# A change to a kernel

A Trainium2 kernel in raw Bass. Each change is traced through the code before it is run; then its result is given, and at the end why.

## The inputs

From the reference program:

~~~python
D_MODEL = 1024
BATCH = 1
SEQ = 512
DEPTH = 2
PLE_DIM = 256
EPS = 1e-6
BLOCK = 128
SB_HEADS = 8
SB_DIM = 64
SB_WIDTH = SB_HEADS * SB_DIM
HG_HEADS = 4
HG_DK = 128
HG_DV = 128
HG_QK = HG_HEADS * HG_DK
HG_V = HG_HEADS * HG_DV
HG_CHUNK = 64
AB_SPLITS = [SB_WIDTH] * 3 + [HG_QK] * 2 + [HG_V] * 2
AB_IN = sum(AB_SPLITS)
AB_OUT = SB_WIDTH + HG_V
SW_HEADS = 16
SW_KV_HEADS = 4
SW_DIM = 64
SW_GROUP = SW_HEADS // SW_KV_HEADS
WINDOW = 128
C_IN = (SW_HEADS + 2 * SW_KV_HEADS) * SW_DIM
C_OUT = SW_HEADS * SW_DIM
N_BUCKETS = 32
MAX_DISTANCE = 128
D_FF = 2816
CONV_W = 3
N_EVEN = (DEPTH + 1) // 2
N_ODD = DEPTH // 2
DEPTH_2 = 1
CHUNK = 64
Q_BLOCK = 128
DIFF_HEADS = 8
DIFF_DH = 64
DIFF_W = DIFF_HEADS * 2 * DIFF_DH
CH_HEADS = 8
CH_DH = 64
CH_W = CH_HEADS * CH_DH
CH_LEFT = 8
REL_CLIP = 128
PEER_HEADS = 8
PEER_NKEYS = 128
PEER_NEXP = PEER_NKEYS * PEER_NKEYS
PEER_DKEY = 128
PEER_TOPK = 16
PEER_BLOCK = 128
IN_COLS = sum(IN_SIZES)
_drawn_inputs = setup_inputs
def setup_inputs(seed=0):
    out = dict(first_inputs(seed))
    for name, value in second_inputs(seed + 1).items():
        if name != "x":
            out[name + "_2"] = value
    return out
def setup_inputs(seed=0):
    import zlib
    import numpy as np
    out = dict(_drawn_inputs(seed))
    spreads = {}
    factors = {'mix_norm': 3.307,
     'hg_out_norm': 5.742,
     'q_norm': 8.0,
     'k_norm': 8.0,
     'sinks': 8.0,
     'ffn_norm': 3.113,
     'ffn_conv_b': 3.078,
     'ple_norm': 8.0,
     'norm1_w_2': 6.333,
     'b_gate_2': 8.0,
     'diff_lq1_2': 8.0,
     'diff_lk1_2': 5.402,
     'diff_lq2_2': 4.599,
     'diff_lk2_2': 3.41,
     'diff_subln_w_2': 8.0,
     'chunk_rel_bias_2': 8.0,
     'norm2_w_2': 8.0,
     'peer_wq_2': 6.434,
     'peer_keys_2': 6.447,
     'peer_u_2': 7.09,
     'peer_v_2': 6.433,
     'final_norm_w_2': 2.782}
    for name, (base, spread) in spreads.items():
        noise = np.random.default_rng([zlib.crc32(name.encode()), seed]).standard_normal(out[name].shape)
        drawn = base * np.exp(spread * noise) if base else spread * noise
        out[name] = __import__('jax').numpy.asarray(drawn.astype(out[name].dtype))
    for name, factor in factors.items():
        out[name] = (out[name] * factor).astype(out[name].dtype)
    return out
~~~

## The kernel

This version passes the check below. Parts that the changes do not touch are left out, as marked.

~~~python
import math
from contextlib import ExitStack, contextmanager
import numpy as np
import concourse.bass as bass
import concourse.mybir as mybir
F32 = mybir.dt.float32
F32R = mybir.dt.float32r
U32 = mybir.dt.uint32
I32 = mybir.dt.int32
ACT = mybir.ActivationFunctionType
ALU = mybir.AluOpType
AX = mybir.AxisListType
P = 128
TOKENS = 512
BLOCKS = TOKENS // P
DENSE_BLOCKS = BLOCKS - 1
DENSE = DENSE_BLOCKS * P
D_MODEL = 1024
D_TILES = D_MODEL // P
EPS = 1e-6
RING = 2
UNROLL = 4
SLOT_TILES = 16
SLOT = SLOT_TILES * P
PIECES = 4
PIECE_TILES = SLOT_TILES // PIECES
PIECE = SLOT // PIECES
SB_HEADS, SB_DIM = 8, 64
HG_HEADS = 4
SW_HEADS, SW_KV = 16, 4
BUCKETS, WINDOW, MAX_DISTANCE = 32, 128, 128
FF_TILES = 2816 // P
CONV = 3
PLE_TILES = 2
DIFF_HEADS = 8
CH_HEADS, REL_CLIP = 8, 128
PEER_HEADS, PEER_KEYS, TOPK = 8, 128, 16
# ... lines 38 to 41 left out
BUCKET_ROWS = 2 * WINDOW + P - 1
# ... lines 43 to 102 left out
def cut(ap, start, size):
    return ap[:, bass.ds(start, size)]
def after(signals):
    return signals + 1
def over_slots(eng, first, count, step):
    rounds = count // UNROLL if count >= 2 * UNROLL else 0
    if rounds:
        with eng.Fori(0, rounds) as r:
            for j in range(UNROLL):
                step(j, r * UNROLL + j, (first + j) % RING, r * (UNROLL // RING) + (first + j) // RING)
    for j in range(UNROLL * rounds, count):
        step(j % UNROLL, j, (first + j) % RING, (first + j) // RING)
# ... lines 115 to 119 left out
def split_product(k, out, left, right, start, stop):
    for n, (a, b) in enumerate(((0, 0), (1, 0), (0, 1))):
# ... lines 122 to 126 left out
class Core:
    def __init__(self, nc, ctx, dram):
        self.nc, self.ctx, self.dram = nc, ctx, dram
        self.period = None
        self.h = self.sbuf("residual", [P, D_TILES * TOKENS])
        self.raw = self.sbuf("weights_raw", [P, RING * SLOT])
        self.ring = ctx.enter_context(nc.sbuf_tensor("weights_split", [P, RING * 2 * SLOT], F32R))
        self.arena = nc.sbuf_base
        assert self.arena % 32 == 0
        self.pointer, self.named = SMALL_AT + 512, 0
        self.consts, self.columns = self.take(CONST_N), self.take(COLUMN_N)
# ... lines 138 to 144 stand in the diff
        self.meetings = self.sem("meetings")
        self.held = self.sem("held")
        self.filled = self.sem("dense_filled")
        self.freed = {"vector": self.sem("dense_freed_vector"), "scalar": self.sem("dense_freed_scalar")}
        self.x_high, self.x_low, self.squared, self.summed, self.inverted = (
            self.sem(s) for s in ("operand_high", "operand_low", "squared", "squares_summed", "norm_inverted"))
        self.fills, self.frees, self.users, self.next_bank = 0, {"vector": 0, "scalar": 0}, {}, 0
        self.counts, self.kept = {}, {}
# ... lines 153 to 158 left out
        before = self.pointer
# ... lines 160 to 171 left out
        before = self.counts.get(name, 0)
        self.counts[name] = before + count
        return before
    def sem(self, name):
        if self.period is None:
            return self.ctx.enter_context(self.nc.semaphore(name))
        self.period_sems.append(self.period.enter_context(self.nc.semaphore(name)))
        return self.period_sems[-1]
    def lasting(self, name):
        if name not in self.kept:
            self.kept[name] = self.ctx.enter_context(self.nc.semaphore(name))
        return self.kept[name]
    def sem_from_one(self, name):
        self.from_one.append(self.sem(name))
        return self.from_one[-1]
    def plan(self, periods):
        stages, before = [], []
        for make in periods:
# ... lines 190 to 192 left out
            made = make()
# ... lines 194 to 201 left out
    def opening(cleared, from_one):
        def tensor(pe):
            for sem in cleared:
                pe.sem_clear(sem)
            for sem in from_one:
                pe.sem_inc(sem, 1)
# ... lines 208 to 230 left out
    def slot_begins(self, pe, place, turn):
        pe.wait_ge(self.weights_ready[place], turn * PIECES + PIECES)
    def piece_begins(self, pe, place, turn, piece):
        pe.wait_ge(self.weights_ready[place], turn * PIECES + piece + 1)
    def release_previous(self, matmul, place):
        matmul.then_inc(self.weights_used[(place - 1) % RING], 1)
class Bank:
    def __init__(self, k, engine, event=None, index=None):
# ... lines 239 to 243 left out
        self.before = k.users.get(index)
# ... lines 245 to 259 left out
        self.memory, self.before, self.free = k.banks[:, index, :], k.users.get(index), free
# ... lines 261 to 297 left out
class Norm:
# ... lines 299 to 301 left out
        self.rstd, self.token_deviation, self.token_rstd = common.rstd, common.token_deviation, common.token_rstd
# ... lines 303 to 311 left out
    def scalar_tile(self, act, n):
        k = self.k
        h = cut(k.h, n * 512, 512)
        k.nc.scalar.activation(self.out.high(n), h, ACT.Copy, scale=k.column(self.gain, n)).then_inc(k.x_high, 1)
# ... lines 316 to 342 left out
    def scalar_root(self, act):
        k = self.k
        self.sum_bank.await_filled(act)
        k.nc.scalar.activation(self.deviation, self.sum_bank.memory, ACT.Sqrt, bias=k.const("eps"),
                               scale=1.0 / D_MODEL).then_inc(k.freed["scalar"], 1)
        if self.by_token:
            self.token_bank.await_filled(act)
            k.nc.scalar.activation(self.token_deviation, self.token_bank.memory[:, 0:BLOCKS], ACT.Sqrt,
                                   bias=k.const("eps"), scale=1.0 / D_MODEL).then_inc(k.freed["scalar"], 1)
    def vector_invert(self, dve):
        k = self.k
        self.sum_bank.await_read(dve)
        k.nc.vector.reciprocal(self.rstd, self.deviation).then_inc(k.inverted, 1)
# ... lines 356 to 362 left out
        self.rstd = k.take(512)
# ... lines 364 to 367 left out
def load_embedding(k, layer, common):
    def scalar(act):
        act.dma_start(common.embedding.rearrange("p (c t) -> p c t", c=PLE_TILES),
                      k.dram["p"][layer]).then_inc(common.embedding_in, 16)
    return Stage(scalar=scalar, meet=False)
def first_norm(k, normed, await_columns, await_input, await_consts):
# ... lines 374 to 379 left out
    def scalar(act):
# ... lines 381 to 384 left out
        for n in range(D_TILES):
            await_input(act, n)
            a.activation(normed.out.high(n), tile(n), ACT.Copy, scale=k.column(normed.gain, n)).then_inc(k.x_high, 1)
# ... lines 388 to 405 left out
def normed_heads(k, normed, tiles, evacuate, parts, width, value_of, meet=False):
    source = normed.out
    first = k.take_tiles(tiles * D_TILES)
    banks = [Bank(k, "vector") for _ in range(2)]
# ... lines 410 to 415 left out
    def tensor(pe):
# ... lines 417 to 421 left out
        for part in range(parts):
            for k0 in range(0, D_TILES, group):
# ... lines 424 to 427 left out
                for b in range(BLOCKS):
                    if k0 == 0:
                        value_banks[part][b].await_free(pe)
# ... lines 431 to 443 left out
    def scalar(act):
        normed.scalar_root(act)
        for part in range(parts):
            for b in range(BLOCKS):
                value_banks[part][b].await_filled(act)
                k.nc.scalar.activation(value_of(part, b), value_banks[part][b].memory[:, 0:width], ACT.Copy,
                                       scale=normed.token_rstd[:, b:b + 1]).then_inc(k.freed["scalar"], 1)
    stage = Stage(tensor, vector, scalar, meet)
    stage.banks, stage.last_value = banks, value_banks[-1][-1]
# ... lines 453 to 455 left out
    banks = [Bank(k, "vector") for _ in range(D_TILES)]
# ... lines 457 to 474 left out
def feed_forward(k, layer, common, normed, after_norm):
# ... lines 476 to 479 left out
    scaled, tapped, convolved, silu_done, multiplied = (
        k.lasting("ffn_" + s) for s in ("scaled", "tapped", "convolved", "silu", "multiplied"))
    pairs_before = layer * FF_TILES
    banks = []
# ... lines 484 to 495 left out
    def vector(dve):
        v = k.nc.vector
        def scale(s):
            for half in range(2):
                bank = banks[s][half]
                bank.await_filled(dve)
                v.tensor_tensor(bank.memory, bank.memory, normed.rstd, ALU.mult).then_inc(scaled, 1)
        def convolve(s):
            for half in range(2):
                y, bank = raw[s % 2][half], banks[s][half].memory
                dve.wait_ge(tapped, 2 * pairs_before + 2 * s + half + 1)
                dve.wait_ge(scaled, 2 * pairs_before + 2 * s + half + 1)
# ... lines 508 to 535 left out
    def scalar(act):
        a = k.nc.scalar
        normed.scalar_root(act)
        def tap(s):
            for half in range(2):
                act.wait_ge(scaled, 2 * pairs_before + 2 * s + half + 1)
                if s >= 2:
                    act.wait_ge(multiplied, pairs_before + s - 1)
                a.activation(raw[s % 2][half], banks[s][half].memory, ACT.Identity,
                             bias=k.column(bias, s + half * FF_TILES),
                             scale=k.column(taps, s + (4 * FF_TILES + half * FF_TILES))).then_inc(tapped, 1)
# ... lines 547 to 549 left out
        def high(s):
            act.wait_ge(multiplied, pairs_before + s + 1)
            a.activation(act_in.high(s), banks[s][1].memory, ACT.Copy).then_inc(k.x_high, 1)
# ... lines 553 to 561 left out
def layer_embedding(k, layer, common, normed, after_norm):
    source = common.embedding
    split = Operand(k, k.take(2 * PLE_TILES * TOKENS, F32R), PLE_TILES)
    scaled, gated, mixed = (k.lasting("ple_" + s) for s in ("scaled", "gated", "mixed"))
    before = layer * D_TILES
# ... lines 567 to 569 left out
    banks = []
# ... lines 571 to 586 left out
    def vector(dve):
        v = k.nc.vector
        for n in range(PLE_TILES):
            dve.wait_ge(k.x_high, split.made_before + n + 1)
# ... lines 591 to 593 left out
        for n in range(D_TILES):
            gate, embedding = banks[n]
            gate.await_filled(dve)
            v.tensor_tensor(gate.memory, gate.memory, normed.rstd, ALU.mult).then_inc(scaled, 1)
# ... lines 598 to 607 left out
    def scalar(act):
        a = k.nc.scalar
        act.wait_ge(common.embedding_in, 16 * (layer + 1))
        for n in range(PLE_TILES):
            a.activation(split.high(n), cut(source, n * 512, 512), ACT.Copy).then_inc(k.x_high, 1)
        normed.scalar_root(act)
        for n in range(D_TILES):
            gate, embedding = banks[n]
            act.wait_ge(scaled, before + n + 1)
# ... lines 617 to 635 left out
        self.bank = Bank(self.k, "vector")
# ... lines 637 to 673 left out
def opening_layer(k, common, hn, after_norm):
# ... lines 675 to 684 left out
    with k.scope(at=X_AT):
        values_b, values_a = units(BLOCKS), units(BLOCKS)
        part, softplus, behind_0, behind_1, odd_queries = (k.take(n) for n in (1280, 1280, 256, 128, 512))
# ... lines 688 to 718 left out
    made = [Bank(k, "vector") for _ in range(3)]
# ... lines 720 to 773 left out
    def split(ap, m):
        v = ap.rearrange("p (n m) -> p n m", m=2 * m)
        return v[:, :, 0:m], v[:, :, m:2 * m]
# ... lines 777 to 1173 left out
    def scalar(act):
# ... lines 1175 to 1231 left out
        def evacuate_values(part, out):
            for b in range(BLOCKS):
                value_banks[part][b].await_filled(act)
                a.activation(out[b], value_banks[part][b].memory, ACT.Copy,
                             scale=normed.token_rstd[:, b:b + 1]).then_inc(k.freed["scalar"], 1)
# ... lines 1237 to 1295 left out
def window_layer(k, common, normed, after_norm):
# ... lines 1297 to 1323 left out
    made, sums, value_banks = [Bank(k, "vector") for _ in range(2)], [], []
# ... lines 1325 to 1491 left out
    def vector(dve):
# ... lines 1493 to 1528 left out
        def invert_half(i, half):
            dve.wait_ge(rooted, i - 1)
            part = cut(deviation, half * 256, 256)
            v.reciprocal(part, part).then_inc(inverted, 1)
        def late_keys(half):
            part = cut(first_deviation[1], half * 256, 256)
# ... lines 1535 to 1589 left out
    def scalar(act):
        a = k.nc.scalar
        def load_table(i):
            act.dma_start(cut(table, 2 * i * BAND, 2 * BAND).rearrange("p (h n) -> p h n", h=2)[:, :, 0:2 * P],
                          skewed(k.dram["window_rows"][2 * i:2 * i + 2], 2, BUCKET_ROWS, 256)).then_inc(table_in[min(i, 2)], 16)
        def opening_square(n):
            made[n].await_read(act)
            a.activation(first_squares[n], first_raw[n], ACT.Square).then_inc(squared, 1)
        def opening_root(n):
            sums[n].await_filled(act)
            a.activation(first_deviation[n], sums[n].memory, ACT.Sqrt, bias=k.const("eps"),
                         scale=1.0 / 64 if n < 2 else 1.0).then_inc(k.freed["scalar"], 1)
        def opening_value(b):
            value_banks[b].await_filled(act)
            a.activation(cut(values, b * 256, 256), value_banks[b].memory[:, 0:256], ACT.Copy,
                         scale=normed.token_rstd[:, b:b + 1]).then_inc(k.freed["scalar"], 1)
        def copy_keys(j):
            for half in range(2):
# ... lines 1608 to 1610 left out
                a.activation(cut(key_pairs[to, :], at, 512), cut(key_pairs[of, :], at, 512), ACT.Copy).then_inc(keys_copied, 1)
# ... lines 1612 to 1615 left out
        def copy(t):
# ... lines 1617 to 1620 left out
            a.activation(halves(turned[t % 3], t), halves(turn_banks[use % 2].memory, t), ACT.Copy).then_inc(copied, 1)
# ... lines 1622 to 1629 left out
        def high(i):
            act.wait_ge(attended, 4 * i + 4)
            a.activation(mixed.high(i), out_banks[i % 2].memory, ACT.Copy).then_inc(k.x_high, 1)
# ... lines 1633 to 1669 left out
def branches(k, common, normed, after_norm):
# ... lines 1671 to 1725 left out
    for t in range(LAST + 1):
# ... lines 1727 to 1730 left out
        if t >= 8 and t % 4 == 0:
            group = t // 4 - 2
            turn_uses[group] = len(turn_free)
            made = out_d.made_before + group + 1 if group < 8 else out_c.made_before + group - 8 + 1
# ... lines 1735 to 1869 left out
    def vector(dve):
# ... lines 1871 to 1894 left out
        def biased_scores(t, f):
# ... lines 1896 to 1900 left out
            v.tensor_tensor_reduce(out=buffer(t, f), in0=score_banks[f].memory[:, 0:(t % 4 + 1) * P], in1=bias_of(t, f),
                                   scale=1.0, scalar=3e38, op0=ALU.add, op1=ALU.min,
# ... lines 1903 to 1913 left out
        def evacuate_dense(n):
            out, scale = dense_place(n)
# ... lines 1916 to 1977 left out
        for n in range(D_TILES):
# ... lines 1979 to 1981 left out
            v.tensor_tensor(gate.memory, gate.memory, common.rstd, ALU.mult).then_inc(scaled_c, 1)
# ... lines 1983 to 2001 left out
    def scalar(act):
        a = k.nc.scalar
        def make_bias(head):
            if head >= 2:
                act.wait_ge(biased, 8 * (head - 1))
            a.activation(bias[head % 2], k.const("distance"), ACT.Copy,
                         scale=cut(k.const("slopes"), head, 1)).then_inc(bias_made, 1)
# ... lines 2009 to 2020 left out
        def copy(t, f):
# ... lines 2022 to 2026 left out
            a.activation(turned[number % 3][:, 0:w], turn_banks[use % 2].memory[:, 0:w], ACT.Copy).then_inc(copied, 1)
# ... lines 2028 to 2034 left out
        def high(group):
            operand, n = (out_d, group) if group < 8 else (out_c, group - 8)
            act.wait_ge(turned_up, turn_uses[group] + 1)
            a.activation(operand.high(n), turn_banks[turn_uses[group] % 2].memory, ACT.Copy,
                         scale=k.column("subln", 0) if group < 8 else 1.0).then_inc(k.x_high, 1)
        def merged_high_tile(n):
            act.wait_ge(merge_made, n + 1)
            a.activation(merged.high(n), last[n][2].memory, ACT.Copy).then_inc(k.x_high, 1)
# ... lines 2043 to 2079 left out
            after_norm.scalar_tile(act, n)
    def whole(pe):
        heads_first.tensor(pe)
        tensor(pe)
    return [Stage(whole, vector, scalar, meet=False)]
def expert_layer(k, common, normed):
    SLOTS, UNITS = PEER_KEYS // 2, 2 * PEER_KEYS
    BATCH, DEPTH, PORTION, GROUP, GROUPS_KEPT = 4, 4, 32, 4, 3
# ... lines 2088 to 2097 stand in the diff
                 (PEER_KEYS + SPARSE_END, 2 * DOTS)]
        if unit <= marks[0][0]:
            return 0
        for (u0, c0), (u1, c1) in zip(marks, marks[1:]):
            if unit <= u1:
                return c0 + (c1 - c0) * (unit - u0) // (u1 - u0)
        return marks[-1][1]
    def share(total, n, count):
# ... lines 2106 to 2122 left out
    with k.scope(at=X_AT):
        staging = [k.take(PEER_KEYS * PORTION) for _ in range(2)]
    with k.scope(at=scratch_at):
        hots = [k.take(2 * BATCH * P) for _ in range(DEPTH)]
        expert_f, expert, share_of, hid, applied = (k.take(P) for _ in range(5))
        result_sums, deviation, rstd, spare = k.take(2 * BLOCKS), k.take(2 * BLOCKS), k.take(BLOCKS), k.take(8)
# ... lines 2129 to 2143 left out
    with k.scope(at=HN_AT):
        gain_row, results = k.take(D_MODEL), [k.take(D_MODEL) for _ in range(2)]
# ... lines 2146 to 2155 left out
    APPLIED = LATE + list(range(len(gathered) - 4, len(gathered)))
# ... lines 2157 to 2164 left out
        half = cut(hn.memory, side * D_TILES * TOKENS, D_TILES * TOKENS)
# ... lines 2166 to 2180 left out
    uses, before = [], []
    for i, home in enumerate(homes):
        uses.append(homes[:i + 1].count(home))
        before.append(max([j for j in range(i) if homes[j] == home], default=None))
    (keys_in, normalised, scored, copied, order, exp_in, exp_out, chosen_ready, turned_up, emptied, activated, hot,
     weighted, made, matrix_copied, iota_placed, multiplied, high_made, ready, used, out_filled, gain_in, result_summed,
     result_sized, result_rooted, result_inverted, result_made, unit_begun, unit_high, residual_turned, residual_kept,
     tokens_turned, indexed, eaten, weighed, applied_made, scaled) = (k.lasting("experts_" + s) for s in (
         "keys_in", "normalised", "scored", "scores_copied", "order", "to_exp", "exped", "chosen", "turned", "emptied",
         "activated", "hot", "weighted", "made", "matrix_copied", "iota_placed", "multiplied", "high_made", "ready",
# ... lines 2191 to 2196 stand in the diff
    results_out = [k.lasting(f"experts_results_out_{n}") for n in range(2)]
    row_in = [k.lasting(f"experts_row_in_{n}") for n in range(len(gathered))]
    query_first = k.take_tiles(8 * D_TILES)
    query_banks = []
    for n in range(D_TILES):
        query_banks.append(Bank(k, "vector"))
        if n == 1:
            normed.reserve_sums()
# ... lines 2205 to 2211 left out
    hidden_banks = [Bank(k, None, (activated, n + 1), index=3 + n % 3) for n in range(PEER_KEYS)]
    token_banks = [Held(k, 6 + n, (eaten, DOTS)) for n in range(2)]
    tokens = k.banks[:, 6:8, :].rearrange("p b n -> p (b n)")
    out_banks = [Held(k, n, None) for n in range(2 * DENSE_BLOCKS)]
    matrix_after = {n: list(share(batches, n - MATRIX_FIRST, MATRIX_COUNT))
                    for n in range(MATRIX_FIRST, MATRIX_FIRST + MATRIX_COUNT)}
    def unit_place(unit):
        slot = first_slot + unit // 2
        return slot % RING, slot // RING
    def by_vector(unit):
        return unit >= PEER_KEYS and unit % 2 == 1
    def halves(unit):
        place, half = unit_place(unit)[0], unit % 2 * D_MODEL
        raw = cut(k.raw, place * SLOT + half, D_MODEL)
        high = cut(k.ring, place * 2 * SLOT + half, D_MODEL)
        low = cut(k.ring, (place * 2 + 1) * SLOT + half, D_MODEL)
        return raw, high, low
    def unit_begins(pe, unit):
        place, turn = unit_place(unit)
        pe.wait_ge(k.weights_ready[place], turn * PIECES + (unit % 2 + 1) * PIECES // 2)
# ... lines 2232 to 2239 left out
        place, j = group % GROUPS_KEPT, keys_of(group)
# ... lines 2241 to 2244 left out
        place, j, c = group % GROUPS_KEPT, keys_of(group), portions - 1
# ... lines 2246 to 2248 left out
        place, slot = group % GROUPS_KEPT, keys_of(group) // 2
# ... lines 2250 to 2252 left out
    def first_groups(sp, slot):
        if slot == first_slot + SLOTS:
            sp.wait_ge(stored[0], 16 * (portions // 2))
            sp.wait_ge(stored[1], 16 * (portions // 2 - 1))
            load_gates(sp, 0, portions - 1)
            sp.wait_ge(matrix_copied, batches)
            load_last_portion(sp, 0)
        if slot == first_slot + SLOTS + 1:
            load_gates(sp, 1, portions - 1)
            load_last_portion(sp, 1)
            for p in range(2):
                sp.wait_ge(hidden_written[p], 16)
            load_hidden(sp, 1)
        if slot == first_slot + SLOTS + 3:
            sp.wait_ge(stored[1], 16 * (portions // 2))
            for place in range(2):
                sp.wait_ge(group_in[place], first_loads[place])
            load_gates(sp, 2, portions)
            for p in range(2):
                sp.wait_ge(hidden_written[p], 32)
            load_hidden(sp, 2)
        at = slot - first_slot - SLOTS
        if at >= 4 and at % 2 == 0 and at // 2 + 1 < PEER_KEYS // GROUP:
            group = at // 2 + 1
            sp.wait_ge(multiplied, GROUP * (group - GROUPS_KEPT + 1))
            if group == GROUPS_KEPT:
                sp.wait_ge(group_in[1], first_loads[1])
            load_gates(sp, group, portions)
            for p in range(2):
                sp.wait_ge(hidden_written[p], 16 * ((PEER_KEYS - GROUP) // 4))
# ... lines 2283 to 2285 left out
    def tensor(pe):
# ... lines 2287 to 2340 left out
        def matrix(g):
            if by_scalar(g):
                pe.wait_ge(scaled, BATCH * sum(by_scalar(n) for n in range(g + 1)))
# ... lines 2344 to 2347 left out
            else:
                pe.wait_ge(emptied, 3 * DENSE_BLOCKS)
# ... lines 2350 to 2353 left out
            last.then_inc(made, 1)
# ... lines 2355 to 2400 left out
        for b in range(DENSE_BLOCKS):
            for half in range(2):
# ... lines 2403 to 2406 left out
                last.then_inc(out_filled, 1)
    def sparse(dve, i):
# ... lines 2409 to 2417 left out
        else:
            if j == 0:
                dve.wait_ge(weighed, 1)
# ... lines 2421 to 2425 left out
    def vector(dve):
# ... lines 2427 to 2511 left out
        def one_hot(g):
            if g >= DEPTH:
                dve.wait_ge(made, g - DEPTH + 1)
# ... lines 2515 to 2546 left out
        def value_low(unit):
            raw, high, low = halves(unit)
            place, turn = unit_place(unit)
            dve.wait_ge(k.weights_ready[place], turn * PIECES + PIECES // 2)
            dve.wait_ge(unit_high, unit + 1)
            v.tensor_tensor(low, raw, high.bitcast(F32), ALU.subtract).then_inc(k.weights_ready[place], PIECES // 2)
        normed.vector_invert(dve)
        for n in range(D_TILES):
            query_banks[n].await_filled(dve)
            v.tensor_tensor(queries.rearrange("p (b h t) -> p h b t", b=BLOCKS, h=PEER_HEADS)[:, n],
                            by_block(query_banks[n].memory), by_block(common.rstd), ALU.mult).then_inc(k.freed["vector"], 1)
# ... lines 2558 to 2564 left out
        dve.wait_ge(emptied, 3 * DENSE_BLOCKS)
        dve.wait_ge(iota_placed, 2)
        for g in range(batches):
            one_hot(g)
            consume(len(share(IN_MATRIX, g, batches)))
            if not by_scalar(g):
                weigh_rows(g)
        consume(BEFORE_GATES)
        for e in range(PEER_KEYS):
            gate(e)
            if e:
                gated_low(e - 1)
                if by_vector(PEER_KEYS + e - 1):
                    value_low(PEER_KEYS + e - 1)
            consume(max(0, planned(PEER_KEYS + e + 1) - sparse_done[0]))
        gated_low(PEER_KEYS - 1)
        if by_vector(UNITS - 1):
# ... lines 2582 to 2594 stand in the diff
                v.scalar_tensor_tensor(out=results[n % 2][:, half * 512:(half + 1) * 512],
                                       in0=k.banks[:, 2 * b + half, :], scalar=rstd[:, n:n + 1],
                                       in1=gain_row[:, half * 512:(half + 1) * 512], op0=ALU.mult,
                                       op1=ALU.mult).then_inc(result_made, 1)
    def scalar(act):
        a = k.nc.scalar
        def unit_split(unit):
            place, turn = unit_place(unit)
            raw, high, _ = halves(unit)
            act.wait_ge(k.raw_in[place], 16 * turn + 16)
            if unit < 2 * RING:
                act.wait_ge(k.weights_used[place], turn + 1)
            else:
                act.wait_ge(unit_begun, unit - 2 * RING + 1)
            a.activation(high, raw, ACT.Copy).then_inc(unit_high, 1)
        def copy_scores(r, s):
# ... lines 2611 to 2613 left out
            for n in range(2):
                a.activation(scores[0][:, (2 * s + n) * 512:(2 * s + n + 1) * 512], score_banks[n].memory,
                             ACT.Copy).then_inc(copied, 1)
        def keep_residual():
            act.wait_ge(residual_turned, 1)
            act.wait_ge(k.x_low, hn.made_before + D_TILES)
            for n in range(2):
                a.activation(residual[:, n * 512:(n + 1) * 512], token_banks[n].memory, ACT.Copy).then_inc(residual_kept, 1)
        def activate(n):
# ... lines 2623 to 2628 left out
            if n % 2 and n < PEER_KEYS - GROUP:
                act.wait_ge(activated, n + 1)
                act.dma_start(k.dram["hidden"][n // 2], buffer).then_inc(hidden_written[n // 2 % 2], 16)
        def empty_choices(r):
            b = ORDER[r]
            act.wait_ge(turned_up, r)
            for n in range(3):
                a.activation(cut(turned, n * DENSE + b * P, P), score_banks[0].memory[:, n * P:(n + 1) * P],
                             ACT.Copy).then_inc(emptied, 1)
        def copy_matrix(g):
# ... lines 2639 to 2642 left out
            act.wait_ge(made, g + 1)
            at = g % per_portion * BATCH
            a.activation(by_key[:, :, at:at + BATCH],
                         score_banks[g % 2].memory.rearrange("p (n t) -> p n t", t=BATCH),
                         ACT.Copy).then_inc(matrix_copied, 1)
            if g % per_portion == per_portion - 1:
                act.wait_ge(matrix_copied, g + 1)
                act.dma_start(k.dram["routing"][portion].rearrange("p j t -> p (j t)"),
                              staging[portion % 2]).then_inc(stored[portion % 2], 16)
        def scale_rows(g):
            act.wait_ge(hot, g + 1)
            for t in range(BATCH):
                row = cut(hots[g % DEPTH], t * P, P)
                a.activation(row, row, ACT.Copy, scale=cut(turned, 2 * DENSE + g * BATCH + t, 1)).then_inc(scaled, 1)
        act.dma_start(key_table, k.dram["peer_keys"]).then_inc(keys_in, 16)
        normed.scalar_root(act)
        for n in range(D_TILES):
            act.wait_ge(normalised, n + 1)
            a.activation(hn_tile(0, n), by_block(common.work[n % 2]), ACT.Copy).then_inc(k.x_high, 1)
            if n == 5:
                unit_split(0)
                unit_split(1)
# ... lines 2665 to 2667 left out
        unit_split(2)
        unit_split(3)
        for n in range(PEER_KEYS):
            for r in range(1, BLOCKS):
                if n in (SCORE_AT[r], SCORE_AT[r] + 1):
                    copy_scores(r, n - SCORE_AT[r])
                if n == TURN_AT[r]:
                    empty_choices(r)
                    if r == BLOCKS - 1:
                        a.activation(iota, k.const("iota"), ACT.Copy).then_inc(iota_placed, 1)
                        act.wait_ge(emptied, 3 * DENSE_BLOCKS)
                        a.activation(shares, cut(turned, 2 * DENSE, DENSE), ACT.Copy).then_inc(iota_placed, 1)
            for r in range(BLOCKS):
                if n == EXP_AT[r]:
                    act.wait_ge(exp_in, r + 1)
                    a.activation(exped_s, shifted, ACT.Exp).then_inc(exp_out, 1)
# ... lines 2684 to 2690 stand in the diff
                    scale_rows(g)
        for p in range(2):
            act.wait_ge(hidden_written[p], 16 * ((PEER_KEYS - GROUP) // 4))
        for e in range(PEER_KEYS):
            if e == 0:
                act.wait_ge(eaten, max(i for i in range(DOTS) if homes[i] in ASKED[len(ALWAYS):]) + 1)
            if e == 2:
                act.wait_ge(eaten, DOTS)
                a.activation(applied, hid, ACT.Gelu).then_inc(weighed, 1)
            if e == SPARSE_END:
                act.wait_ge(eaten, max(i for i in range(2 * DOTS) if homes[i] > LATE[-1]) + 1)
                act.dma_start(gain_row, k.dram["final_row"]).then_inc(gain_in, 16)
            act.wait_ge(multiplied, e + 1)
# ... lines 2704 to 2713 stand in the diff
                else:
                    act.wait_ge(out_filled, 2 * b + half + 1)
                a.activation(squares[half], k.banks[:, 2 * b + half, :], ACT.Square,
                             accum_out=result_sums[:, 2 * n + half:2 * n + half + 1]).then_inc(result_summed, 1)
            act.wait_ge(result_sized, n + 1)
            a.activation(deviation[:, BLOCKS + n:BLOCKS + n + 1], deviation[:, n:n + 1], ACT.Sqrt, bias=k.const("eps"),
# ... lines 2720 to 2730 stand in the diff
        issued = [0]
        def fetch(i):
            home = homes[i]
            if i == 0:
                pool.wait_ge(indexed, 1)
            if uses[i] == 1:
                if home == 2 or home in ASKED[len(ALWAYS):]:
                    pool.wait_ge(scored, 2 if home == 2 else 2 * (home - len(ALWAYS)) + 4)
# ... lines 2739 to 2744 left out
            table = k.dram["peer_u"] if i < DOTS else k.dram["peer_v"]
# ... lines 2746 to 2749 left out
        def make_low(unit, n):
            raw, high, low = halves(unit)
            k.nc.gpsimd.tensor_tensor(cut(low, n * PIECE, PIECE), cut(raw, n * PIECE, PIECE),
                                      cut(high, n * PIECE, PIECE).bitcast(F32),
                                      ALU.subtract).then_inc(k.weights_ready[unit_place(unit)[0]], 1)
        for unit in range(UNITS):
            if not by_vector(unit):
                pool.wait_ge(unit_high, unit + 1)
                k.hold(pool)
                for n in range(PIECES // 2):
                    make_low(unit, n)
            if unit < PEER_KEYS:
                ahead = 4 if unit < 32 else 5 if unit < 54 else 6
                goal = planned(unit - 3) + ahead if unit > 20 else 0
            else:
                goal = min(2 * DOTS, planned(unit) + 8)
            if unit < PEER_KEYS + 3:
# ... lines 2767 to 2778 left out
def load_inputs(k):
# ... lines 2780 to 2784 left out
    def load_part(eng, n):
        at, count = PARTS[n]
        eng.dma_start(cut(k.h, at * 512, count * 512), cut(k.dram["x"], at * 512, count * 512)).then_inc(x_in[n], 16)
    def load(act):
        act.dma_start(cut(k.columns, gain_at, gain_width), cut(k.dram["columns"], gain_at, gain_width)).then_inc(gain_in, 16)
        load_part(act, 0)
    def load_constants(sp):
        sp.dma_start(cut(k.columns, rest, COLUMN_N - rest), cut(k.dram["columns"], rest, COLUMN_N - rest)).then_inc(columns_in, 16)
        sp.dma_start(k.consts[:, :], k.dram["consts"]).then_inc(consts_in, 16)
    def await_columns(act):
        act.wait_ge(gain_in, 16)
    def await_tile(act, n):
        for part, (at, _) in enumerate(PARTS):
            if at == n:
                act.wait_ge(x_in[part], 16)
# ... lines 2800 to 2802 left out
    k.load_part, k.load_constants = load_part, load_constants
    return load, await_columns, await_tile, await_consts
def program(nc, dram):
    ctx = ExitStack()
    with ctx:
        k = Core(nc, ctx, dram)
# ... lines 2809 to 2828 left out
        def run(eng, which):
            met = 0
            for stage in stages:
                part = {"tensor": stage.tensor, "vector": stage.vector, "scalar": stage.scalar}[which]
                if part:
                    part(eng)
# ... lines 2835 to 2838 left out
        block = ctx.enter_context(nc.Block())
        @block.sync
        def _(sp):
            def load(place, slot, turn):
                if turn is not None:
                    sp.wait_ge(k.weights_ready[place], turn * PIECES)
                sp.dma_start(k.raw[:, place * SLOT:(place + 1) * SLOT],
                             dram["weights"][bass.ds(slot, 1)].rearrange("s p n -> (s p) n")
# ... lines 2847 to 2856 stand in the diff
            k.load_late(sp)
            values_first = k.hidden_first + PEER_KEYS // 2
            with sp.Fori(1, values_first // RING) as turn:
                for place in range(RING):
                    load(place, turn * RING + place, turn)
# ... lines 2862 to 2876 stand in the diff
                def make_high(n):
                    k.nc.gpsimd.tensor_scalar(cut(high, n * PIECE, PIECE), cut(raw, n * PIECE, PIECE), 1.0, 1.0,
                                              ALU.mult, ALU.mult).then_inc(k.high_made, 1)
                def make_low(n):
                    pool.wait_ge(k.high_made, turn * (RING * PIECES) + (place * PIECES + n + 1))
# ... lines 2882 to 2896 stand in the diff
            k.expert_pool(pool)
        @block.tensor
        def _(pe):
            for place in range(RING - 1):
                pe.sem_inc(k.weights_used[place], 1)
            run(pe, "tensor")
        @block.vector
        def _(dve):
# ... lines 2905 to 2920 left out
        both = [feature(w, t).reshape(D_TILES, t, P, P) for w, t in ((gate, D_TILES), (mix, PLE_TILES))]
        return np.concatenate(both, axis=1).reshape(-1, P, P)
# ... lines 2923 to 2987 left out
def build(nc, shapes):
    dram = {n: nc.dram_tensor(f"in_{n}", s, F32, kind="ExternalInput").ap() for n, s in shapes.items()}
    dram["out"] = nc.dram_tensor("out_0", (TOKENS, D_MODEL), F32, kind="ExternalOutput").ap()
    dram["window_rows"] = nc.dram_tensor("window_rows", (SW_HEADS, P, BUCKET_ROWS), F32).ap()
    dram["chunk_rows"] = nc.dram_tensor("chunk_rows", (CH_HEADS, P, TOKENS + P - 1), F32).ap()
    dram["hidden"] = nc.dram_tensor("hidden", (PEER_KEYS // 2, P, 2 * DENSE), F32).ap()
    dram["routing"] = nc.dram_tensor("routing", (DENSE // 32, P, PEER_KEYS, 32), F32).ap()
# ... lines 2995 to 3004 left out
~~~

## The check

Each version is built for the chip and then run in the instruction-level simulator with its race detector on. The run must end, and the outputs must be finite and agree with the reference within bounds. A version can fail by a data race, a semaphore race, a deadlock, NaN or inf, wrong values, a read of memory that it has not written, or a refusal by the build. The simulator fills memory that was never written with NaN and refuses most reads of bytes that still belong to an earlier tile.

## Change 1, to the kernel above

~~~diff
--- before.py
+++ after.py
@@ -138,7 +138,7 @@
         assert self.arena + self.pointer <= nc.sbuf_usable_end
         self.banks = ctx.enter_context(nc.psum_tensor("banks", [P, 8, 512], F32))
         self.raw_in = [self.sem(f"weights_raw_in_{i}") for i in range(RING)]
-        self.first_piece_in = self.sem("weights_first_piece_in")
+        self.piece_in = [self.sem(f"weights_piece_in_{n}") for n in range(2)]
         self.high_made = self.sem("weights_high_made")
         self.weights_ready = [self.sem(f"weights_split_{i}") for i in range(RING)]
         self.weights_used = [self.sem(f"weights_used_{i}") for i in range(RING)]
@@ -2088,10 +2088,11 @@
     batches, per_portion, portions = DENSE // BATCH, PORTION // BATCH, DENSE // PORTION
     lists = 2 * PEER_HEADS
     ORDER = [DENSE_BLOCKS] + list(range(DENSE_BLOCKS))
+    RESULT_ORDER = [DENSE_BLOCKS] + list(range(DENSE_BLOCKS))
     DOTS = P
     SCORE_AT, EXP_AT, TURN_AT = [0, 8, 27, 50], [15, 38, 60, 82], [None, 45, 67, 88]
     MATRIX_FIRST, MATRIX_COUNT = 89, 34
-    IN_ROUTE, IN_MATRIX, BEFORE_GATES = [0, 22, 22, 22], 50, 8
+    IN_ROUTE, IN_MATRIX, BEFORE_GATES = [0, 22, 22, 22], 50, 12
     SPARSE_END = 123
     def planned(unit):
         marks = [(19, 0), (42, 22), (64, 44), (86, 66), (122, 116), (PEER_KEYS, DOTS - 4), (PEER_KEYS + 2, DOTS), (PEER_KEYS + 3, DOTS),
@@ -2191,6 +2192,8 @@
          "used", "out_filled", "gain_in", "result_summed", "result_sized", "result_rooted", "result_inverted",
          "result_made", "unit_begun", "unit_high", "residual_turned", "residual_kept", "tokens_turned", "indexed",
          "sparse_eaten", "weighed", "applied_made", "scaled"))
+    last_weighed, last_made, last_scaled, last_half_out = (
+        k.lasting("experts_last_" + s) for s in ("weighed", "made", "scaled", "half_out"))
     hidden_written = [k.lasting(f"experts_hidden_written_{n}") for n in range(2)]
     stored = [k.lasting(f"experts_stored_{n}") for n in range(2)]
     group_in = [k.lasting(f"experts_group_in_{n}") for n in range(GROUPS_KEPT)]
@@ -2582,13 +2585,24 @@
             value_low(UNITS - 1)
         consume(2 * DOTS - sparse_done[0])
         dve.wait_ge(gain_in, 16)
-        for n, b in enumerate(ORDER):
+        for n, b in enumerate(RESULT_ORDER):
+            if n == BLOCKS - 1:
+                dve.wait_ge(results_out[n % 2], 16)
+                for half in range(2):
+                    dve.wait_ge(out_filled, 2 * b + half + 1)
+                    v.tensor_tensor(results[n % 2][:, half * 512:(half + 1) * 512], k.banks[:, 2 * b + half, :],
+                                    gain_row[:, half * 512:(half + 1) * 512], ALU.mult).then_inc(last_weighed, 1)
             dve.wait_ge(result_summed, 2 * n + 2)
             v.tensor_tensor(deviation[:, n:n + 1], result_sums[:, 2 * n:2 * n + 1], result_sums[:, 2 * n + 1:2 * n + 2],
                             ALU.add).then_inc(result_sized, 1)
             dve.wait_ge(result_rooted, n + 1)
             v.reciprocal(rstd[:, n:n + 1], deviation[:, BLOCKS + n:BLOCKS + n + 1]).then_inc(result_inverted, 1)
             dve.wait_ge(result_inverted, n + 1)
+            if n == BLOCKS - 1:
+                dve.wait_ge(last_weighed, 2)
+                half = cut(results[n % 2], 512, 512)
+                v.tensor_scalar(half, half, rstd[:, n:n + 1], None, ALU.mult).then_inc(last_made, 1)
+                continue
             if n >= 2:
                 dve.wait_ge(results_out[n % 2], 16)
             for half in range(2):
@@ -2684,7 +2698,7 @@
             activate(n)
             for g in matrix_after.get(n, ()):
                 copy_matrix(g)
-            if n + 2 * RING < PEER_KEYS + 3:
+            if n + 2 * RING < PEER_KEYS + 2:
                 unit_split(n + 2 * RING)
             for g in matrix_after.get(n + 1, ()):
                 if by_scalar(g):
@@ -2704,10 +2718,12 @@
             if e >= 4:
                 act.wait_ge(used, e - 3)
             a.activation(operand_high(e % 4), gated[e % 2], ACT.Copy).then_inc(high_made, 1)
+            if e == 1:
+                unit_split(PEER_KEYS + 2)
             if e >= 3:
                 unit_split(PEER_KEYS + e)
         a.activation(spare[:, 0:1], k.const("eps"), ACT.Sqrt)
-        for n, b in enumerate(ORDER):
+        for n, b in enumerate(RESULT_ORDER):
             for half in range(2):
                 if n == 0:
                     act.wait_ge(eaten, 2 * DOTS)
@@ -2720,11 +2736,25 @@
                          scale=1.0 / D_MODEL).then_inc(result_rooted, 1)
             if n:
                 send(act, n - 1)
-        send(act, BLOCKS - 1)
-        for p in range(2):
-            act.wait_ge(results_out[p], 16 * (BLOCKS // 2))
+        n = BLOCKS - 1
+        half = cut(results[n % 2], 0, 512)
+        act.wait_ge(last_weighed, 1)
+        act.wait_ge(result_inverted, n + 1)
+        a.activation(half, half, ACT.Copy, scale=rstd[:, n:n + 1]).then_inc(last_scaled, 1)
+        act.wait_ge(last_scaled, 1)
+        act.dma_start(last_rows(0), half).then_inc(results_out[n % 2], 16)
+        act.wait_ge(results_out[0], 16 * (BLOCKS // 2))
+        act.wait_ge(results_out[1], 16 * (BLOCKS // 2))
+    def last_rows(half):
+        b = RESULT_ORDER[BLOCKS - 1]
+        return k.dram["out"][b * P:(b + 1) * P, half * 512:(half + 1) * 512]
+    def send_last_half(sp):
+        sp.wait_ge(last_made, 1)
+        sp.dma_start(last_rows(1), cut(results[(BLOCKS - 1) % 2], 512, 512)).then_inc(last_half_out, 16)
+        sp.wait_ge(last_half_out, 16)
+    k.send_last_half = send_last_half
     def send(act, n):
-        b = ORDER[n]
+        b = RESULT_ORDER[n]
         act.wait_ge(result_made, 2 * n + 2)
         act.dma_start(k.dram["out"][b * P:(b + 1) * P, :], results[n % 2]).then_inc(results_out[n % 2], 16)
     def pool_part(pool):
@@ -2847,10 +2877,12 @@
                              ).then_inc(k.raw_in[place], 16)
             def load_columns(start, stop, signal):
                 sp.dma_start(k.raw[:, start:stop], dram["weights"][0][:, start:stop]).then_inc(signal, 16)
-            load_columns(0, PIECE, k.first_piece_in)
+            load_columns(0, PIECE, k.piece_in[0])
             k.load_part(sp, 1)
-            load_columns(PIECE, SLOT, k.raw_in[0])
-            for part in range(2, 5):
+            load_columns(PIECE, 2 * PIECE, k.piece_in[1])
+            k.load_part(sp, 2)
+            load_columns(2 * PIECE, SLOT, k.raw_in[0])
+            for part in range(3, 5):
                 k.load_part(sp, part)
             load(1, 1, None)
             k.load_constants(sp)
@@ -2862,15 +2894,14 @@
             for slot in range(values_first, k.slots):
                 load(slot % RING, slot, slot // RING)
                 k.after_load(sp, slot)
+            k.send_last_half(sp)
         @block.gpsimd
         def _(pool):
-            def split(place, turn, in_two=False):
+            def split(place, turn, by_piece=False):
                 raw = k.raw[:, place * SLOT:(place + 1) * SLOT]
                 high = k.ring[:, place * 2 * SLOT:place * 2 * SLOT + SLOT]
                 low = k.ring[:, place * 2 * SLOT + SLOT:(place + 1) * 2 * SLOT]
-                if in_two:
-                    pool.wait_ge(k.first_piece_in, 16)
-                else:
+                if not by_piece:
                     pool.wait_ge(k.raw_in[place], turn * 16 + 16)
                 pool.wait_ge(k.weights_used[place], turn + 1)
                 k.hold(pool)
@@ -2882,15 +2913,21 @@
                     k.nc.gpsimd.tensor_tensor(cut(low, n * PIECE, PIECE), cut(raw, n * PIECE, PIECE),
                                               cut(high, n * PIECE, PIECE).bitcast(F32),
                                               ALU.subtract).then_inc(k.weights_ready[place], 1)
-                make_high(0)
-                if in_two:
+                ahead = 0
+                if by_piece:
+                    for n in range(2):
+                        pool.wait_ge(k.piece_in[n], 16)
+                        make_high(n)
+                        make_low(n)
                     pool.wait_ge(k.raw_in[place], 16)
-                for n in range(1, PIECES):
+                    ahead = 2
+                make_high(ahead)
+                for n in range(ahead + 1, PIECES):
                     make_high(n)
                     make_low(n - 1)
                 make_low(PIECES - 1)
             for place in range(RING):
-                split(place, 0, in_two=place == 0)
+                split(place, 0, by_piece=place == 0)
             with pool.Fori(1, k.hidden_first // RING) as turn:
                 for place in range(RING):
                     split(place, turn)
~~~

### Trace

1. The hunks in order:
- `first_piece_in` becomes `piece_in[0..1]`, one more semaphore.
- `RESULT_ORDER` is added with the value of `ORDER`, [3, 0, 1, 2]. `BEFORE_GATES` goes from 8 to 12.
- Four lasting semaphores are added: weighed, made, scaled, half_out.
- Vector tail: the last block (n=3, b=2, banks 4 and 5) is multiplied by the gain early, and half 1 is scaled in place.
- `unit_split(130)` moves from n=126 to e==1.
- Scalar tail: half 0 of `results[1]` is scaled and sent by scalar, half 1 by sync.
- Sync start: slot 0 arrives as columns 0:512, 512:1024 and 1024:2048, interleaved with the x parts. `send_last_half` is called at the end.
- Pool start: slot 0 is split piece by piece.

2. Startup loads. Do all bytes have a signal? Piece 0 signals `piece_in[0]`, piece 1 signals `piece_in[1]`, and pieces 2 and 3 signal `raw_in[0]` with 16. Parts 1, 2, 3 and 4 are each loaded once by sync, and part 0 by scalar. `raw_in[0]` still receives 16 in turn 0, so the turn-1 wait of 32 keeps its meaning.

3. Pool split of slot 0. Trip n=0 waits `piece_in[0]`, makes high 0, then low 0 waits `high_made` 1. Trip n=1 waits `piece_in[1]`, and low 1 waits 2. After `raw_in[0]`, `make_high(2)` runs. Loop n=3 makes high 3 and low 2 (wait 3), and the final low 3 waits 4. That is four highs and four lows in piece order, so `weights_ready[0]` reaches 4. For other calls `ahead` is 0 and the old sequence results. No byte is read before its piece has landed.

4. `BEFORE_GATES`. Vector consumes 66 in routing and 50 in the matrix, then 12: 128 = `DOTS`. Can pool supply 128 rows before gate 0? At unit 127, `planned(124)` is 118 and `ahead` is 6, so the goal is 124. At unit 128 the goal is 124 + 8 = 132. That needs `unit_high` 129, made by scalar at n=124, which still happens in the hidden loop. At e=0, `planned(129)` is 126, so `max(0, ...)` gives 0; at e=1, `planned(130)` is 128, again 0. Row 128, which waits `weighed`, is still consumed only at e=3 or later. Some waits in `fetch` are left out; the printed ones close no cycle.

5. `unit_split(130)`. The hidden loop now ends with n+4 < 130, so unit 129 is its last. Scalar then issues 130 at e=1 and 131 at e=3: the order is intact and no unit is missing. Does e=1 depend on unit 130? Scalar waits `multiplied` 2, from gate 1. Gate 1 follows the 128 dots, and pool has goals of 132 and 133 before it blocks on unit 130. `value_low(129)` needs `unit_high` 130, already given. Unit 130 serves e=2, and scalar reaches its split before waiting on `multiplied` 3. Its own wait, `unit_begun` 127, is met by hidden work that precedes e=0. No cycle appears in the printed lines.

6. Output buffer in the tail. `results[1]` was sent at n=1. Vector waits `results_out[1]` 16 before rewriting it; the next increment to that semaphore comes only after `last_weighed`, which follows that wait. The final counts are 32 on `results_out[0]` (n=0, 2) and 32 on `results_out[1]` (n=1, last half 0). Half 0 is touched by scalar after `last_weighed` 1, half 1 by vector after `last_weighed` 2, so they are disjoint columns. Both scalings wait `result_inverted` 4. Scalar waits `last_scaled` before its DMA, and sync waits `last_made`. The arithmetic (bank × gain) × rstd is the same product in another order, and fp32 rounding changes it only slightly.

7. Operands. The vector multiply has one PSUM input and one SBUF input; `tensor_scalar` and the activation use [P,1] scalars. All are legal. The total of semaphores is not printed, so five more against the 256 on the core, of which some are reserved, cannot be added up.

8. PSUM banks in the tail. The old vector code read banks 4 and 5 only after `result_summed` 8, sized, rooted and inverted, that is after both scalar squares. The new code reads them under `dve.wait_ge(out_filled, 2 * b + half + 1)`, counts 5 and 6. Scalar reads the same banks under `act.wait_ge(out_filled, 2 * b + half + 1)` for `ACT.Square`. Is there another edge between these two reads?

9. Scalar sequence: n=2 squares, wait `result_sized` 3, root, `send(act, 1)`, then n=3 squares of banks 4 and 5. Vector sequence: n=2 results, wait `results_out[1]` 16, `out_filled` 5, read bank 4, `out_filled` 6, read bank 5, and only then wait `result_summed` 8. The DMA wait orders vector after the issue of `send(1)`, which comes before the squares, not after them. `last_weighed` is awaited by scalar only after its squares. So the squares and the vector multiplies are unordered in both directions.

10. Is a read against a read harmless? The bytes are unchanged by either. The Trainium skill, on PSUM bank collisions, says that scalar and vector accesses to one bank and quadrant at once raise `PSUM_COLLISION`, reads against reads included, with wrong data returned. Both reads cover all 128 partitions, so all four quadrants meet. The DMA behind `results_out[1]` has a fixed cost near 2 µs, and two 512-column squares take well under that, so in time the squares probably finish first. That is a likelihood of timing, not an edge.

11. Do the other blocks share this? For n=0..2 vector reads the banks after `result_inverted`, behind the squares, while scalar moves on to other banks. Tensor has finished bank 4 at count 5 and bank 5 at count 6, so no tensor write meets these reads.

12. Weighing. Startup, the split order, the earlier dots and the output halves all close. The open place is the scalar square against the early vector multiply on banks 4 and 5, with only the shared `out_filled` in front of both. If the detector treats two unordered reads of a bank as a conflict, as the chip does, this is met first. If it only counts pairs with a write, or actual overlap in time, the version would pass. The forecast is a PSUM bank conflict, with real doubt.

Verdict before the run: it fails with a data race (chance of passing: 45 in 100).

### Result

The version failed with a data race.

~~~text
PsumBankConflict: PSUM bank conflict (core 0): DVE READ(banks) and the earlier Activation READ(banks) both use PSUM bank 4, partitions 0-31, and nothing orders them: the earlier instruction is Activation instruction #1903 and engine DVE is only synchronized with Activation instructions through #1901.
Prior Instruction I-28816 : ACT Activation wait:S[experts_out_filled]>=5 out=[dt.float32@memory_202_250_set:[[512, 128], [1, 512]], dt.float32@memory_174_222_set+6:[[8, 128], [1, 1]]] in=[dt.float32@banks_set+2048:[[4096, 128], [1, 512]], 0, 1, 0] func=ActivationFunctionType.Square  update:S[experts_result_summed]++1
Current Instruction I-24568 : DVE TensorTensor wait:S[experts_out_filled]>=5 out=[dt.float32@memory_201_249_set:[[1024, 128], [1, 512]]] in=[dt.float32@banks_set+2048:[[4096, 128], [1, 512]], dt.float32@memory_199_247_set:[[1024, 128], [1, 512]]] op=AluOpType.mult  update:S[experts_last_weighed]++1
~~~

## Trying a fix

Steps 8 to 10 found this fault: the message's DVE TensorTensor and Activation Square both wait `experts_out_filled` >= 5 and read bank 4. DVE knows Activation only through #1901, and the Square is #1903. Bank 5 has the same gap, so each multiply needs its own half's `result_summed`.

~~~diff
--- before.py
+++ after.py
@@ -2590,5 +2590,5 @@
                 dve.wait_ge(results_out[n % 2], 16)
                 for half in range(2):
-                    dve.wait_ge(out_filled, 2 * b + half + 1)
+                    dve.wait_ge(result_summed, 2 * n + half + 1)
                     v.tensor_tensor(results[n % 2][:, half * 512:(half + 1) * 512], k.banks[:, 2 * b + half, :],
                                     gain_row[:, half * 512:(half + 1) * 512], ALU.mult).then_inc(last_weighed, 1)
~~~

At n=3 the waits become `result_summed` 7 and 8, one per square of banks 4 and 5. Each square itself follows `out_filled` 5 or 6, so the matmul stays ordered too. Scalar needs nothing from the early multiplies before its squares, so no cycle arises. Both multiplies still precede the root. The remaining risk is a fault in the split output sends, which the first failure could have hidden; their counts close on paper. Chance of passing: 90 in 100.

The patched version passed the check.

The run confirms that order from `result_summed` 7 and 8 removes the conflicts on banks 4 and 5, and that the split sends pass this check; the patched version was not run on a chip. The patch cures the fault. It gives up the overlap of a multiply with the square of its own bank, while the bank 4 multiply may still run beside the bank 5 square. No other printed place needs mending.

## Why change 1 failed

Two engines' accesses to one PSUM bank and quadrant need an order between them, read against read included. The rule is in the Trainium skill on PSUM bank collisions. A wait on the producer that both readers share gives no such order. In the kernel before change 1, every vector read of banks 4 and 5 in the closing loop over the blocks stood behind `result_inverted`, hence behind `result_summed` 8.

On a chip (not run), overlapping reads raise `PSUM_COLLISION` and mostly return wrong data, per the same skill page. Whether they overlap depends on timing.

The trace in hindsight. The forecast was right, and steps 8 and 9 decided it. Step 10's timing, "the squares probably finish first", is a guess: both reads also wait for `out_filled` 5, so a late fill could release them together. The result settles step 12's doubt: the checker reports two unordered reads of one bank. Step 4 leaned on left-out waits in `fetch`, and step 7 could not total the semaphores. The patched version keeps the startup split, the `BEFORE_GATES` of 12 and the moved `unit_split`, so none of those fails this check.

To carry over. When a PSUM access is hoisted above a wait, check that it is still ordered against every other engine's access to the same bank and quadrant, reads included; a shared wait on the producer does not order two readers.
